# A change to a kernel

A Trainium2 kernel in raw Bass. Each change is traced through the code before it is run; then its result is given, and at the end why.

## The inputs

From the reference program:

~~~python
D_MODEL = 2048
BATCH = 1
SEQ = 256
DEPTH = 1
CHUNK = 64
Q_BLOCK = 128
SB_HEADS = 8
SB_HEAD_DIM = 128
SB_WIDTH = SB_HEADS * SB_HEAD_DIM
SGU_GROUPS = 8
SGU_GROUP_DIM = 128
SGU_WIDTH = SGU_GROUPS * SGU_GROUP_DIM
SGU_LEN = 128
D_FF = 4 * D_MODEL
IN_COLS = 3 * SB_WIDTH + 2 * SGU_WIDTH + 2 * D_MODEL
EPS = 1e-6
GRID_W = 64
CTX_LEN = 256
D_MIX = D_MODEL
HEAD_DIM = 128
NA_WIDTH = D_MIX // 2
NA_HEADS = NA_WIDTH // HEAD_DIM
NA_KH = 8
NA_KW = 16
FN_WIDTH = D_MIX // 4
FN_GROUPS = 4
FN_GROUP_DIM = FN_WIDTH // FN_GROUPS
HY_WIDTH = D_MIX - NA_WIDTH - FN_WIDTH
HY_ORDER = 2
HY_BANDS = 16
HY_EMB = 1 + 2 * HY_BANDS
HY_FILTER_HIDDEN = 64
HY_FAST_DECAY = 0.3
HY_SLOW_DECAY = 1.5
HY_TARGET = 1e-2
HY_MIN_DECAY = math.log(HY_TARGET) / HY_SLOW_DECAY
HY_MAX_DECAY = math.log(HY_TARGET) / HY_FAST_DECAY
CONV_W = 3
D_FF_2 = 11 * D_MODEL // 4
D_IN = 3 * NA_WIDTH + FN_WIDTH + (HY_ORDER + 1) * HY_WIDTH
N_MOD = 6
_drawn_inputs = setup_inputs
def setup_inputs(seed=0):
    out = dict(first_inputs(seed))
    for name, value in second_inputs(seed + 1).items():
        if name != "x":
            out[name + "_2"] = value
    return out
def setup_inputs(seed=0):
    import zlib
    import numpy as np
    out = dict(_drawn_inputs(seed))
    spreads = {}
    factors = {'g_q': 7.911,
     'g_k': 7.71,
     'sgu_ln_g': 3.755,
     'sgu_ln_b': 8.0,
     'b_spatial': 3.613,
     'ada_b_2': 3.287,
     'norm1_g_2': 8.0,
     'norm2_g_2': 8.0,
     'na_rpb_2': 64.0,
     'hy_conv_b_2': 33.996,
     'hy_b1_2': 8.0,
     'hy_b2_2': 8.0,
     'hy_freq_2': 8.0,
     'hy_bias_2': 8.0,
     'mix_norm_g_2': 29.558,
     'ffn_conv_b_2': 23.864,
     'final_norm_g_2': 7.538}
    for name, (base, spread) in spreads.items():
        noise = np.random.default_rng([zlib.crc32(name.encode()), seed]).standard_normal(out[name].shape)
        drawn = base * np.exp(spread * noise) if base else spread * noise
        out[name] = jnp.asarray(drawn.astype(out[name].dtype))
    for name, factor in factors.items():
        out[name] = (out[name] * factor).astype(out[name].dtype)
    return out
~~~

## The kernel

This version passes the check below. Parts that the changes do not touch are left out, as marked.

~~~python
import math
import numpy as np
import concourse.bass as bass
from concourse import mybir
from contextlib import ExitStack
P = 128
T = 256
TT = T // P
D = 2048
KC = D // P
NB = 512
FT = NB // P
SLOTS = 4
HEADS = 8
DH = 128
CHUNK = 64
GRID_W, NA_KH, NA_KW = 64, 8, 16
ROWS = T // GRID_W
FNG = 4
HW = 512
HT = HW // P
D_FF1, D_FF2 = 8192, 5632
STEPS1, STEPS2 = D_FF1 // NB, D_FF2 // NB
N_MOD = 6
# ... lines 25 to 28 left out
COLS = {}
# ... lines 30 to 33 left out
    COLS[_name] = (_n, _w)
    _n += _w
NCOLS = _n
# ... lines 37 to 44 left out
C_IN2 = C_FF1_TAIL + 3 * SLOTS
C_OUT2 = C_IN2 + 10 * SLOTS
# ... lines 47 to 51 left out
Q_IN2 = Q_FF1_TAIL + 9
# ... lines 53 to 61 left out
ADA_GROUPS = N_MOD * KC // FT
# ... lines 63 to 67 left out
T_BIAS, T_ATT2 = 17, 21
# ... lines 69 to 72 left out
class Place:
    def __init__(self, base, i=None, per=0):
        self.base, self.i, self.per = base, i, per
    def plus(self, n):
        return Place(self.base + n, self.i, self.per)
    def value(self, mul=1, plus=0):
        v = self.base * mul + plus
        return v if self.i is None else self.i * (self.per * mul) + v
    def turns(self, n, plus=0, mul=1):
        v = (self.base // n + plus) * mul
        return v if self.i is None else self.i * (self.per // n * mul) + v
    def since(self, n):
        return self.i is not None or self.base >= n
    @property
    def slot(self):
        return self.base % 2
class Chain:
    def __init__(self, eng, sem):
        self.eng, self.sem, self.n = eng, sem, 0
    def did(self, ins):
        ins.then_inc(self.sem, 1)
        self.n += 1
# ... lines 95 to 108 left out
def build_program(nc, d, out):
# ... lines 110 to 114 left out
    with ExitStack() as ctx:
        def at(name, shape, offset, dt=f32):
            return nc.alloc_sbuf_tensor_at(name, shape, dt, offset=base + offset)
        def sem(name):
            return ctx.enter_context(nc.semaphore(name))
        K = 1024
# ... lines 121 to 130 left out
        CON = 128 * K + 288
        cols = at("cols", [P, NCOLS], CON)
# ... lines 133 to 143 left out
        AR = small + 5664
# ... lines 145 to 170 left out
        t1 = 112 * K + 192
# ... lines 172 to 190 left out
        q2 = at("q2", [P, HEADS, T], AR)
        k2 = at("k2", [P, HEADS, T], AR + 8 * K)
        v2 = at("v2", [P, TT, 1024], AR + 16 * K)
        kc2 = at("kc2", [P, HEADS, T], AR + 24 * K)
        vc2 = at("vc2", [P, TT, 1024], AR + 32 * K)
        CH = at("CH", [P, KC, T], AR + 40 * K, f32r)
        CL = at("CL", [P, KC, T], AR + 56 * K, f32r)
        bia = at("bia", [P, TT, HEADS * ROWS, GRID_W], AR + 40 * K)
        hyC = at("hyC", [P, 12, T], AR + 56 * K)
        fX = at("fX", [P, TT, 512], AR + 68 * K)
        fY = at("fY", [P, FNG, T], AR + 68 * K)
        S2 = at("S2", [P, 2, 2 * T], t1)
# ... lines 203 to 211 stand in the diff
        YS = at("YS", [P, 4, HW], AR + 48 * K)
# ... lines 213 to 225 stand in the diff
        fT = [at("fT0", [P, TT, HT, P], AR + 40 * K), at("fT1", [P, TT, HT, P], t1 + 4 * K)]
        PS = ctx.enter_context(nc.psum_tensor("PS", [P, 8, 512], f32))
        def acc_ws(s):
            return PS[:, 2 * s:2 * s + 2, :].rearrange("p b (h t) -> p (b h) t", t=T)
        def acc_as(s):
            return PS[:, 2 * s:2 * s + 2, :]
        def bank(n):
            return PS[:, n, :]
        def ctx_as(n):
            return PS[:, 4 + 2 * (n % 2):6 + 2 * (n % 2), :]
# ... lines 236 to 247 left out
        acc_free = [sem("acc_free0"), sem("acc_free1")]
# ... lines 249 to 257 left out
        ada_acc = sem("ada_acc")
        ada_sum = sem("ada_sum")
        act_own = sem("act_own")
        dve_own = sem("dve_own")
        names = (
            "cols_in mats_in eps_set ln_in cx_in bias_in four_in e_in mlp_in mlp3_in gi_in outs norm_sq norm_sum "
            "norm_rt last_x idle_set in_sq norm_h ctx_sq qk_sqd qk_sum qk_rt q_done z_done zs_done zneg_done l_done lk_done cum_done "
# ... lines 265 to 271 stand in the diff
        block = ctx.enter_context(nc.Block())
        @block.sync
        def _(sp):
            def load(c, src):
                if c.since(SLOTS):
                    sp.wait_ge(hi_done, c.value(2, -6))
                    sp.wait_ge(lo_done, c.value(2, -6))
                sp.dma_start(RAW[:, c.base % SLOTS], src).then_inc(raw_in[c.base % SLOTS], 16)
# ... lines 280 to 288 left out
            def load_x(n):
                sp.dma_start(X[:, 4 * n:4 * n + 4, :], xq[n]).then_inc(x_in[n], 16)
            sp.dma_start(cols[:, :], d["cols"]).then_inc(sm["cols_in"], 16)
            load_x(0)
            def load_piece1(c):
                a, n = divmod(c - T_ADA, S_ADA)
                if 0 <= a < ADA_GATE and n in ADA_AT[a]:
                    n = ADA_AT[a].index(n)
                    order = 8 * a + n
                    if order >= 2:
                        sp.wait_ge(ada1_acc, 4 * order - 4)
                    if a == 5:
                        sp.wait_ge(sm["s_done"], 4)
# ... lines 302 to 304 left out
            for c in range(C_FF1):
# ... lines 306 to 314 left out
                if c == 0:
                    sp.dma_start(RAW[:, 0, 0:HF], src[:, 0:HF, :]).then_inc(w_first, 16)
                    sp.dma_start(RAW[:, 0, HF:FT], src[:, HF:FT, :]).then_inc(raw_in[0], 16)
# ... lines 318 to 322 left out
                if c == 2:
                    load_x(3)
                    sp.dma_start(mats[:, :, :], d["mats"]).then_inc(sm["mats_in"], 16)
                if c == 7:
                    for dst, name in ((lng[:, :], "ln_g"), (lnb[:, :], "ln_b"),
                                      (bsp[:, :, :], "b_sp"), (wsp[:, :, :], "w_sp")):
                        sp.dma_start(dst, d[name]).then_inc(sm["ln_in"], 16)
                load_piece1(c - 2)
            def load_piece(a, n, order):
                if order.since(2):
                    sp.wait_ge(ada_acc, order.value(2, -2))
# ... lines 334 to 348 left out
            sp.wait_ge(pe_half, 2 * C_FF1)
            sp.dma_start(CX[:, :, :], d["ctx"].rearrange("(k p) t -> p k t", p=P)).then_inc(sm["cx_in"], 16)
            ff1_step(Place(0), True)
            ff1_step(Place(1))
            with sp.Fori(0, FF1_ITERS) as i:
                ff1_step(Place(2, i, 2))
                ff1_step(Place(3, i, 2))
            for s in range(3 * SLOTS):
                g, r = divmod(s, SLOTS)
                load(Place(C_FF1_TAIL + s), cut(w_ff1, r, (STEPS1 - 1) * NB) if g == 0 else
                     w_ff2[STEPS1 - 3 + g][:, :, r * NB:(r + 1) * NB])
                if s < 2:
                    load_piece(Place(ADA_GROUPS - 3), s + 6, Place(8 * (STEPS1 - 2) + s - 2))
                for n in range(16):
                    if ADA_TAIL[n] == s - 1:
# ... lines 364 to 388 stand in the diff
                out2_load(t)
            def ff2_step(j):
                c, _ = ff2_place(j)
                wide(c, w_up, j.value(NB, NB))
                wide(c.plus(SLOTS), w_up, j.value(NB, D_FF2 + NB))
                down(c.plus(2 * SLOTS), w_down, j)
            wide(Place(C_FF2), w_up, 0)
# ... lines 396 to 401 left out
            for n in range(4):
                sp.wait_ge(sm["norm_h"], QUARTERS[N_LAST] + n + 1)
                sp.dma_start(out.rearrange("(k p) t -> p k t", p=P)[:, 4 * n:4 * n + 4, :],
                             NT[:, 4 * n:4 * n + 4, :]).then_inc(sm["outs"], 16)
            sp.wait_ge(sm["outs"], 64)
        @block.scalar
        def _(act):
            own = Chain(act, act_own)
            A = nc.scalar.activation
            def logs_and_exps():
                act.preload_act_table_set("natural_log_exp_and_others")
            def high_half(c, h):
                if c.i is None and c.base == 0:
                    act.wait_ge(raw_in[0] if h else w_first, 16)
                elif h == 0:
                    act.wait_ge(raw_in[c.base % SLOTS], c.turns(SLOTS, 1, 16))
# ... lines 418 to 420 left out
                A(WH[:, c.base % 2, hs], RAW[:, c.base % SLOTS, hs], ACT.Copy).then_inc(hi_done, 1)
            def high(c):
                high_half(c, 0)
                high_half(c, 1)
            def done(c):
                act.wait_ge(pe_half, c.value(2, 2))
            def evac(c, q, dst, fn, ws=True, scale=1.0):
                done(c)
                A(dst, acc_ws(q.slot) if ws else acc_as(q.slot), fn, scale=scale).then_inc(acc_free[q.slot], 1)
# ... lines 430 to 451 left out
            def last_squares(dst, q, before):
                for k in range(4):
                    if k < 3:
                        act.wait_ge(sm["last_x"], before + k + 1)
                    else:
                        act.wait_ge(acc_free[q.slot], q.turns(2, 1))
                    A(dst[:, 12 + k, :], X[:, 12 + k, :], ACT.Square).then_inc(sm["norm_sq"], 1)
# ... lines 459 to 503 left out
            for n in (2, 3):
                A(NT[:, 4 * n:4 * n + 4, :], X[:, 4 * n:4 * n + 4, :], ACT.Square).then_inc(sm["in_sq"], 1)
# ... lines 506 to 543 left out
            def attention_step(h, t):
                if t == 1:
# ... lines 546 to 548 left out
                    A(zs[:, :], bank(4)[:, 0:384], ACT.Copy, scale=SCALE).then_inc(sm["zs_done"], 1)
# ... lines 550 to 552 left out
                    A(zneg[:, :], zneg[:, :], ACT.Ln, bias=1.0).then_inc(sm["l_done"], 1)
# ... lines 554 to 558 left out
                if t == 5:
                    act.wait_ge(sm["pv_done"], h + 1)
                    A(qT[:, h, :], bank(5)[:, 0:T], ACT.Copy).then_inc(sm["o_done"], 1)
            def branch_high(n):
                done(Place(C_OAB - 4 + n))
                if n == 0:
                    act.wait_ge(sm["o_done"], HEADS)
                    act.wait_ge(sm["s_done"], 4)
                split_high(XH, (qT if n < 2 else uT)[:, 4 * (n % 2):4 * (n % 2) + 4, :], n)
            def residual_high(n):
                q = Place(Q_OUT1 + n)
                act.wait_ge(acc_free[q.slot], q.turns(2, 1))
                gain_high("g_ff", n)
            for c in range(6, C_OAB):
# ... lines 573 to 582 left out
                if T_QK <= c < T_QK + 16 and (c - T_QK) % 4 == 0:
                    n = (c - T_QK) // 4
                    q = Place(n)
                    act.wait_ge(acc_free[q.slot], q.turns(2, 1))
# ... lines 587 to 629 left out
            def hidden_high(q, j):
                act.wait_ge(acc_free[q.slot], q.turns(2, 1))
                if j.since(1):
                    act.wait_ge(sm["hid_lo"], j.value())
                A(HH[:, j.base % 2], FR[:, :, :], ACT.Square).then_inc(sm["hid_hi"], 1)
                A(FQ[:, :, :], FR[:, :, :], ACT.Square).then_inc(sm["relu_sq"], 1)
            def context_norm(step, s):
                if step == 0 and 1 <= s < 5:
# ... lines 638 to 640 left out
                    A(CSQ[:, 4 * n:4 * n + 4, :], CX[:, 4 * n:4 * n + 4, :], ACT.Square).then_inc(sm["ctx_sq"], 1)
# ... lines 642 to 668 left out
            def project2_out(n):
                c, q = Place(C_IN2 + 4 * n + 3), Place(Q_IN2 + n)
                t4 = slice(4 * (n % 2), 4 * (n % 2) + 4)
                c5 = slice((n % 2) * NB, (n % 2 + 1) * NB)
                if n < 2:
                    evac(c, q, k2[:, t4, :], ACT.Copy)
                    A(kc2[:, t4, :], ctx_ws(n), ACT.Copy).then_inc(sm["ctx_free"], 1)
                elif n < 4:
                    evac(c, q, v2[:, :, c5], ACT.Copy, ws=False)
                    A(vc2[:, :, c5], ctx_as(n), ACT.Copy).then_inc(sm["ctx_free"], 1)
                elif n < 6:
                    evac(c, q, q2[:, t4, :], ACT.Copy, scale=SCALE)
                elif n == 6:
                    evac(c, q, fX[:, :, :], ACT.Copy, ws=False)
            def attention2_step(t):
                u = t - T_ATT2 - 2
                if 0 <= u < 2 * HEADS:
                    b = u % 2
                    act.wait_ge(sm["sm_done"], u + 1)
                    if u >= 2:
                        act.wait_ge(sm["tp_done"], u - 1)
                    A(P2[:, b, :], S2[:, b, :], ACT.Exp, bias=smx[:, b, 0:1],
                      accum_out=smx[:, b, 1:2]).then_inc(sm["exp_done"], 1)
                u = t - T_ATT2 - 6
                if 0 <= u < 2 * HEADS and u % 2:
# ... lines 694 to 710 stand in the diff
                    A(hdn1[:, :], sr[0:64, 0, :], ACT.Sin).then_inc(sm["mlp_sin"], 1)
# ... lines 712 to 717 stand in the diff
                    .then_inc(sm["fq_done"], 1)
            def fourier_ends():
                act.wait_ge(sm["fq_done"], 2)
                A(fY[:, :, 0:T:P], fQ[:, :, 0:T:P], ACT.Copy).then_inc(sm["fy_ends"], 1)
            def spectrum(n):
                act.wait_ge(sm["ks_ps"], n + 1)
                A(KS[:, n // 4, n % 4, :], bank(n % 2), ACT.Copy).then_inc(sm["ks_done"], 1)
            def to_tokens(o):
                for t in range(TT):
                    act.wait_ge(sm["zt_ps"], TT * o + t + 1)
                    A(zt[:, t, :], bank(2 + t), ACT.Copy).then_inc(sm["zt_done"], 1)
            def group_high(norm, n):
                act.wait_ge(sm["norm_h"], QUARTERS[norm] + n - {N_A: 0, N_F: 2, N_H: 3}[norm] + 1)
                split_high(XH, SM[:, 4 * n:4 * n + 4, :], n)
# ... lines 732 to 750 stand in the diff
            for n in range(4):
                spectrum(n)
            group_high(N_A, 0)
            group_high(N_A, 1)
            for n in range(4, 8):
                spectrum(n)
            root(N_F, 512)
            to_tokens(1)
            group_high(N_F, 2)
            high(Place(C_OUT2 + 2))
            high(Place(C_OUT2 + 3))
# ... lines 762 to 768 left out
            def hidden_gate(c, q, j):
# ... lines 770 to 772 left out
                A(GS[:, :, :], acc_ws(q.slot), ACT.Copy).then_inc(acc_free[q.slot], 1)
# ... lines 774 to 776 left out
            def hidden_high2(q, j):
                act.wait_ge(acc_free[q.slot], q.turns(2, 1))
                A(HH[:, j.base % 2], FQ[:, :, :], ACT.Copy).then_inc(sm["hid_hi"], 1)
# ... lines 780 to 807 left out
        def _(dve):
            own = Chain(dve, dve_own)
            V = nc.vector
            stt, tt, ts = V.scalar_tensor_tensor, V.tensor_tensor, V.tensor_scalar
# ... lines 812 to 819 left out
            def low(c):
                low_half(c, 0)
                low_half(c, 1)
            def done(c):
                dve.wait_ge(pe_half, c.value(2, 2))
            def settled(ins):
                own.did(ins)
                own.settle()
            def quarter(x, n):
                return x[:, 4 * n:4 * n + 4, :]
            def folded(dst, n):
                k = 4 * n
                settled(tt(dst[:, k:k + 2, :], dst[:, k:k + 2, :], dst[:, k + 2:k + 4, :], ALU.add))
                tt(dst[:, k, :], dst[:, k, :], dst[:, k + 1, :], ALU.add).then_inc(sm["norm_sq"], 1)
# ... lines 834 to 837 left out
            def add_squares(dst, n, part):
                settled(tt(quarter(dst, 0), quarter(dst, 0), quarter(dst, n), ALU.add))
                if part:
                    folded(dst, 0)
# ... lines 842 to 940 left out
            def scaled_out(g):
                done(Place(4 * g + 3))
                tt(quarter(qT, g), acc_ws(g), rt_in[:, :].unsqueeze(1).to_broadcast([P, FT, T]), ALU.mult)\
                    .then_inc(acc_free[g], 1)
# ... lines 945 to 1004 left out
            def mod_out(a):
                dve.wait_ge(sm["mt_done"], a.value(1, 1))
                n = a.value(FT)
                for v in range(2 if a.i is None and a.base < ADA_GATE else 1):
                    dst = mod[:, n:n + FT, v] if a.i is None else mod[:, bass.ds(n, FT), v]
                    ins = V.reduce_sum(dst, bank(column_bank(a) + v).rearrange("p (f c) -> p f c", c=P), AX.X)
                ins.then_inc(sm["mod_done"], 1)
# ... lines 1012 to 1086 left out
            def residual(g):
                q = Place(Q_OUT1 + g)
                done(Place(C_OUT1 + 4 * g + 3))
                tt(quarter(X, g), acc_ws(q.slot), quarter(X, g), ALU.add).then_inc(acc_free[q.slot], 1)
            def residual_squares(c0, q0, g, residual):
                residual(g)
                q = Place(q0 + g)
                dve.wait_ge(acc_free[q.slot], q.turns(2, 1))
# ... lines 1095 to 1116 left out
            def relu_scaled(c, q, j):
# ... lines 1118 to 1121 left out
                stt(FR[:, :, :], acc_ws(q.slot), 0.0, rt_ff1.unsqueeze(1).to_broadcast([P, FT, T]), ALU.max, ALU.mult)\
                    .then_inc(acc_free[q.slot], 1)
# ... lines 1124 to 1129 left out
            def down_out(q, c, s):
                done(c)
                tt(quarter(X, s), acc_ws(q.slot), quarter(X, s), ALU.add).then_inc(acc_free[q.slot], 1)
# ... lines 1133 to 1135 left out
            def add_ada_bias(n0, n1):
                dve.wait_ge(sm["mod_done"], n1 // FT)
                for a in range(2 if n0 == 0 else 1):
                    own.did(tt(mod[:, n0:n1, a], mod[:, n0:n1, a], col("ada_b", n0, n1 - n0), ALU.add))
                own.settle()
# ... lines 1141 to 1154 left out
            def add_piece(a, n, order):
                dve.wait_ge(ada_in[order.base % 2], order.turns(2, 1, 16))
# ... lines 1157 to 1165 left out
                if n == 7:
                    dve.wait_ge(ada_acc, order.value(2, 2))
                    acc = adac[:, a.base % 2, :, :]
                    tt(acc[:, 0, :], acc[:, 0, :], acc[:, 1, :], ALU.add).then_inc(ada_sum, 1)
# ... lines 1170 to 1193 left out
            def complete(q, n, part):
                dve.wait_ge(acc_free[q.slot], q.turns(2, 1))
# ... lines 1196 to 1229 left out
            def attention2_step(t):
                u = t - T_ATT2 - 1
                if 0 <= u < 2 * HEADS:
                    b, h, tile = u % 2, u // 2, u % 2
                    dve.wait_ge(sm["sc_done"], u + 1)
                    if u >= 2:
                        dve.wait_ge(sm["exp_done"], u - 1)
                    if u == 0:
                        dve.wait_ge(sm["bias_in"], 16)
                    own.did(tt(S2[:, b, 0:T].rearrange("p (r c) -> p r c", c=GRID_W),
                               bank(4 + b)[:, 0:T].rearrange("p (r c) -> p r c", c=GRID_W),
                               bia[:, tile, ROWS * h:ROWS * h + ROWS, :], ALU.add))
                    own.did(V.tensor_copy(S2[:, b, T:2 * T], bank(4 + b)[:, T:2 * T]))
                    own.settle()
                    settled(V.reduce_max(smx[:, b, 3:4], S2[:, b, :], AX.X))
                    ts(smx[:, b, 0:1], smx[:, b, 3:4], -1.0, None, ALU.mult).then_inc(sm["sm_done"], 1)
                u = t - T_ATT2 - 2
                if 0 <= u < 2 * HEADS:
                    b = u % 2
                    dve.wait_ge(sm["exp_done"], u + 1)
                    settled(V.reciprocal(smx[:, b, 2:3], smx[:, b, 1:2]))
                    ts(P2[:, b, :], P2[:, b, :], smx[:, b, 2:3], None, ALU.mult).then_inc(sm["pn_done"], 1)
                u = t - T_ATT2 - 4
                if 0 <= u < 2 * HEADS:
                    h, tile = u // 2, u % 2
                    dve.wait_ge(sm["tp_done"], u + 1)
                    if h >= 2:
                        dve.wait_ge(sm["pv2_done"], h - 1)
                    V.tensor_copy(PT[:, h % 2, :, tile * P:(tile + 1) * P],
                                  bank(6).rearrange("p (k q) -> p k q", q=P)).then_inc(sm["pt_done"], 1)
            def short_conv(m, tap):
                q = Place(Q_IN2 + 7 + m)
                src = acc_ws(q.slot)
                done(Place(C_IN2 + 4 * (7 + m) + 3))
                for k in range(4):
                    n = 4 * m + k
                    w = col("hy_w", 12 * (1, 0, 2)[tap] + n)
                    if tap == 0:
                        ins = ts(hyC[:, n, :], src[:, k, :], w, col("hy_b", n), ALU.mult, ALU.add)
                    elif tap == 1:
                        ins = stt(hyC[:, n, 1:T], src[:, k, 0:T - 1], w, hyC[:, n, 1:T], ALU.mult, ALU.add)
                    else:
                        ins = stt(hyC[:, n, 0:T - 1], src[:, k, 1:T], w, hyC[:, n, 0:T - 1], ALU.mult, ALU.add)
                if tap < 2:
# ... lines 1274 to 1287 stand in the diff
            def sine_argument(n):
# ... lines 1289 to 1328 stand in the diff
                    dve.wait_ge(sm["hf_done"], n)
                b = 4 + 2 * (n % 2)
                ins = tt(hSD[:, o, :, t, :], PS[:, b:b + 2, :], dec[:, t, :].unsqueeze(1).to_broadcast([P, 2, HW]),
                         ALU.mult)
                if t == 0:
# ... lines 1334 to 1339 stand in the diff
                dve.wait_ge(sm["ks_done"], 4 * o + 4)
                dve.wait_ge(sm["hf_done"], 4)
                if o:
                    dve.wait_ge(sm["ys_done"], o)
                    dve.wait_ge(sm["fold_done"], o + 1)
                re, im = PS[:, 4:6, :], PS[:, 6:8, :]
                own.did(tt(pp[:, 0], re, KS[:, o, 0:2, :], ALU.mult))
                own.did(tt(pp[:, 1], im, KS[:, o, 2:4, :], ALU.mult))
                own.settle()
                settled(tt(YS[:, 0:2, :], pp[:, 0], pp[:, 1], ALU.subtract))
# ... lines 1350 to 1352 left out
                tt(YS[:, 2:4, :], pp[:, 0], pp[:, 1], ALU.add).then_inc(sm["ys_done"], 1)
            def gated_output(o):
                dve.wait_ge(sm["ys_done"], o + 1)
# ... lines 1356 to 1368 left out
                dve.wait_ge(sm["yi_ps"], o + 1)
# ... lines 1370 to 1373 left out
                if o == 0:
# ... lines 1375 to 1378 left out
                    tt(fT[1][:, 1], zT2[:, 0], zT2[:, 1], ALU.subtract).then_inc(sm["fold_done"], 1)
                else:
                    own.did(tt(gate[:, :, 0:P], tmp[:, 0], gate[:, :, 0:P], ALU.mult))
                    tt(gate[:, :, P:T], tmp[:, 1, :, P - 1::-1], gate[:, :, P:T], ALU.mult).then_inc(sm["hz_done"], 1)
# ... lines 1383 to 1387 left out
            dve.wait_ge(sm["fy_done"], 1)
# ... lines 1389 to 1397 left out
            dve.wait_ge(sm["zf_ps"], 2)
# ... lines 1399 to 1403 left out
            dve.wait_ge(sm["hz_done"], 1)
# ... lines 1405 to 1411 left out
            def residual2(g):
# ... lines 1413 to 1419 left out
                ins.then_inc(acc_free[q.slot], 1)
# ... lines 1421 to 1430 left out
            def gate_conv(q, j, s):
                w = lambda n, k: cw[:, 4 * k + n:4 * k + n + 1]
                if s == 0:
                    c0 = j.value(4 * FT, COLS["ff_w"][0])
                    src = cols[:, c0:c0 + 4 * FT] if j.i is None else cols[:, bass.ds(c0, 4 * FT)]
                    V.tensor_copy(cw[:, :], src).then_inc(sm["cw_done"], 1)
                    dve.wait_ge(acc_free[q.slot], q.turns(2, 1))
                    dve.wait_ge(sm["cw_done"], j.value(1, 1))
                    for k in range(FT):
                        ins = ts(CV[:, k, :], GS[:, k, :], w(1, k), w(3, k), ALU.mult, ALU.add)
                    ins.then_inc(sm["conv_a"], 1)
                if s == 1:
                    dve.wait_ge(sm["conv_a"], j.value(1, 1))
                    for k in range(FT):
                        ins = stt(CV[:, k, 1:T], GS[:, k, 0:T - 1], w(0, k), CV[:, k, 1:T], ALU.mult, ALU.add)
                    ins.then_inc(sm["conv_b"], 1)
                if s == 2:
                    dve.wait_ge(sm["conv_b"], j.value(1, 1))
# ... lines 1449 to 1451 left out
            def gated(q, c, j):
# ... lines 1453 to 1455 left out
                tt(FQ[:, :, :], acc_ws(q.slot), CV[:, :, :], ALU.mult).then_inc(acc_free[q.slot], 1)
            def down_out2(q, c, s, last=False):
# ... lines 1458 to 1463 left out
                ins.then_inc(acc_free[q.slot], 1)
# ... lines 1465 to 1507 left out
        def _(pe):
            MM = nc.tensor.matmul
# ... lines 1510 to 1513 left out
            def use(q):
                if q.since(2):
                    pe.wait_ge(acc_free[q.slot], q.turns(2))
# ... lines 1517 to 1589 left out
            def spatial_gating(n):
                pe.wait_ge(sm["mix_done"], TT + 1)
# ... lines 1592 to 1606 left out
            def attention_step(h, t):
# ... lines 1608 to 1615 left out
                if t == 2:
# ... lines 1617 to 1620 left out
                    MM(bank(5)[:, P:T], ones, lk[:, T:384], start=False, stop=True).then_inc(sm["cum_done"], 1)
                if t == 4:
                    pe.wait_ge(sm["am_done"], h + 1)
                    if h == 0:
                        for n in range(2):
                            pe.wait_ge(acc_free[n], 3)
# ... lines 1627 to 1699 left out
            def beside_context(n, s):
                if s == 0 and n >= 2:
                    pe.wait_ge(sm["ctx_free"], n - 1)
                if s == 0 and n == 1:
                    pe.wait_ge(sm["norm_rt"], N_MIX_IN + 1)
                    pe.wait_ge(sm["mod_done"], ADA_GROUPS)
# ... lines 1706 to 1715 left out
            def attention2_step(t):
                u = t - T_ATT2
                if 0 <= u < 2 * HEADS:
                    b, h, tile = u % 2, u // 2, u % 2
                    if u >= 2:
                        pe.wait_ge(sm["sm_done"], u - 1)
                    elif u == 0:
                        pe.wait_ge(sm["ctx_free"], 4)
                    if u % 8 == 0:
                        q = Place(Q_IN2 + 4 + u // 8)
                        pe.wait_ge(acc_free[q.slot], q.turns(2, 1))
                    qs = q2[:, h, tile * P:(tile + 1) * P]
                    MM(bank(4 + b)[:, 0:T], qs, k2[:, h, :], start=True, stop=True)
                    MM(bank(4 + b)[:, T:2 * T], qs, kc2[:, h, :], start=True, stop=True).then_inc(sm["sc_done"], 1)
                u = t - T_ATT2 - 5
# ... lines 1731 to 1736 stand in the diff
                    for k in range(4):
                        ins = MM(bank(7)[:, 0:T], (v2 if k < 2 else vc2)[:, k % 2, c], PT[:, h % 2, k, :],
                                 start=k == 0, stop=k == 3)
                    ins.then_inc(sm["pv2_done"], 1)
                u = t - T_ATT2 - 3
                if 0 <= u < 2 * HEADS:
                    b = u % 2
                    pe.wait_ge(sm["pn_done"], u + 1)
                    if u >= 1:
                        pe.wait_ge(sm["pt_done"], u)
                    for k in range(4):
                        ins = nc.tensor.transpose(bank(6)[:, k * P:(k + 1) * P], P2[:, b, k * P:(k + 1) * P], ident)
                    ins.then_inc(sm["tp_done"], 1)
            pe.wait_ge(x_lo, 4 * E_CTX + 4)
            beside_context(0, 0)
            norm_sum(N_MIX_IN, SQ)
            beside_context(0, 1)
            for t in range(10 * SLOTS):
                n, s = divmod(t, SLOTS)
                if t == 2:
# ... lines 1757 to 1762 stand in the diff
            def fourier_tokens(n):
                if n >= 2:
                    pe.wait_ge(sm["fu_done"], n - 1)
                for t in range(TT):
# ... lines 1767 to 1785 stand in the diff
                pe.wait_ge(sm["fu_done"], n + 1)
                for m in range(2):
                    t = slice(0, P + 1) if m == 0 else slice(P + 1, T)
                    c0 = n % 2 * T
                    ins = MM(bank(6 + n // 2)[:, c0 + t.start:c0 + t.stop], fcd[:, m, :], fU[:, n, t],
                             start=True, stop=True)
                if n % 2:
                    ins.then_inc(sm["fy_ps"], 1)
            def to_tokens(o):
                pe.wait_ge(sm["fold_done"], o + 1)
                for t in range(TT):
# ... lines 1797 to 1812 stand in the diff
                if n >= 2:
                    pe.wait_ge(sm["ks_done"], n - 1)
                for t in range(TT):
                    ins = MM(bank(n % 2), Ef[:, 4 * t + m, :], hSD[:, o, m // 2, t, :],
                             start=t == 0, stop=t == 1)
                ins.then_inc(sm["ks_ps"], 1)
            def forward(o):
                pe.wait_ge(sm["zt_done"], TT * (o + 1))
                if o == 0:
                    pe.wait_ge(sm["hf_done"], 4)
                for w in range(4):
                    ins = MM(bank(4 + w), Ef[:, 8 + w, :], zt[:, w // 2, :], start=True, stop=True)
                ins.then_inc(sm["zf_ps"], 1)
            def inverse(o):
                pe.wait_ge(sm["ys_done"], o + 1)
                for k in range(HT):
                    for w in range(4):
                        ins = MM(bank(2 + 2 * o + w // 2)[:, k * P:(k + 1) * P], YS[:, w, k * P:(k + 1) * P],
                                 Gi[:, w, :], start=w % 2 == 0, stop=w % 2 == 1)
                ins.then_inc(sm["yi_ps"], 1)
# ... lines 1833 to 1848 stand in the diff
            for n in range(1, 4):
                spectrum(n)
            forward(0)
            for n in range(4, 8):
                spectrum(n)
            pe.wait_ge(sm["ks_done"], 7)
            norm_sum(N_F, SM)
# ... lines 1856 to 1869 left out
            pe.wait_ge(sm["hz_done"], 1)
# ... lines 1871 to 1922 left out
def lay_out(v):
# ... lines 1924 to 1934 left out
    parts = dict(g_mix=columns(v["g_mix"]), g_q=columns(v["g_q"]), g_k=columns(v["g_k"]), g_ff=columns(v["g_ff"]),
# ... lines 1936 to 1939 left out
                 mlp=twice(np.stack([v["hy_b1_2"][0], v["hy_b2_2"][0], v["hy_freq_2"][0]], 1)))
# ... lines 1941 to 1947 left out
    rows = [[[NA_KH - 1 + r - (2 * t + half) for r in range(ROWS)] for t in range(TT)] for half in range(2)]
# ... lines 1949 to 1968 left out
~~~

## The check

Each version is built for the chip and then run in the instruction-level simulator with its race detector on. The run must end, and the outputs must be finite and agree with the reference within bounds. A version can fail by a data race, a semaphore race, a deadlock, NaN or inf, wrong values, a read of memory that it has not written, or a refusal by the build. The simulator fills memory that was never written with NaN and refuses most reads of bytes that still belong to an earlier tile. The race detector takes semaphore waits and drains, with what follows from them, as order. Queue order serves between TensorE's matmuls and transposes, except in the row-tile case below; on another engine it does not order a compute instruction's write after an earlier compute instruction's read, whatever the distance. It also counts as data races, when nothing orders them, two engines on one PSUM bank and 32-partition quadrant, reads included; two matmuls from different row tiles of one tiling mode into one bank and quadrant; and two Pool instructions in which different Q7 cores both read or both write the same 16 partitions, the cores being counted from each operand's start partition. A wait on an engine's compute instruction covers its earlier compute instructions. Most reads of SBUF or PSUM bytes last written under another tensor's name are refused, padding included.

## Change 1, to the kernel above

~~~diff
--- before.py
+++ after.py
@@ -203,9 +203,9 @@
         P2 = at("P2", [P, 2, 2 * T], t1 + 4 * K)
         PT = at("PT", [P, 2, 4, T], t1 + 8 * K)
         SM = at("SM", [P, KC, T], AR + 8 * K)
-        fcl = at("fcl", [P, TT, T], 80 * K + 192)
-        fcd = at("fcd", [P, 2, P], 84 * K + 192)
-        fU = at("fU", [P, FNG, T], 88 * K + 192)
+        fcl = at("fcl", [P, TT, T], 100 * K + 192)
+        fcd = at("fcd", [P, 2, P], 102 * K + 192)
+        fU = at("fU", [P, FNG, T], t1)
         fQ = at("fQ", [P, FNG, T], t1 + 8 * K)
         KS = at("KS", [P, 2, 4, HW], AR + 24 * K)
         zt = at("zt", [P, TT, HW], AR + 44 * K)
@@ -213,13 +213,13 @@
         hSD = at("hSD", [P, 2, 2, TT, HW], 80 * K + 192)
         dec = at("dec", [P, TT, HW], 96 * K + 192)
         Ef = at("Ef", [P, 12, P], 104 * K + 192)
-        pz = at("pz", [33, T], 85 * K + 192)
-        w1h = at("w1h", [33, 64], 86 * K + 192)
-        w2h = at("w2h", [64, 2, 64], 86 * K + 192 + 512)
-        w3h = at("w3h", [P, 2, HW], t1)
-        hdn1 = at("hdn1", [64, T], AR + 52 * K)
-        hdn2 = at("hdn2", [P, 2, T], AR + 53 * K)
+        pz = at("pz", [33, T], AR + 8 * K)
+        w1h = at("w1h", [33, 64], AR + 9 * K)
+        w2h = at("w2h", [64, 2, 64], AR + 9 * K + 512)
+        hdn1 = at("hdn1", [64, T], AR + 10 * K)
         sr = at("sr", [P, 2, T], AR + 24 * K)
+        hdn2 = at("hdn2", [P, 2, T], AR + 26 * K)
+        w3h = at("w3h", [P, 2, HW], AR + 28 * K)
         pp = at("pp", [P, 2, 2, HW], t1)
         zT2 = at("zT2", [P, TT, HT, P], t1 + 8 * K)
         Gi = at("Gi", [P, 4, P], t1 + 12 * K)
@@ -265,7 +265,7 @@
             "la_done a_done am_done pv_done o_done ln_var ln_root mix_done sgu_ps s_done b_free merged csig_done "
             "csil_done mt_done mod_done relu_sq hid_hi hid_lo ctx_free sc_done sm_done exp_done "
             "pn_done tp_done pt_done pv2_done a2_done fu_ps fu_done fy_ps fq_done fy_ends fy_done mlp_ps mlp_arg mlp_sin hf_ps "
-            "hf_done fold_done ks_ps ks_done zt_ps zt_done zf_ps ys_done yi_ps hz_done mix_sq cw_done conv_a conv_b "
+            "hf_done fold_done ks_ps ks_done zt_ps zt_done zf_ps ys_done yi_ps hz_done mix_sq dec_in cw_done conv_a conv_b "
             "conv_done gelu_done").split()
         sm = {n: sem(n) for n in names}
         HF = FT // 2
@@ -364,25 +364,28 @@
                         load_piece(Place(ADA_GROUPS - 2 + n // 8), n % 8, Place(8 * (STEPS1 - 2) + n))
             for n, n0 in enumerate(IN2_COLS):
                 wide(Place(C_IN2 + 4 * n), w_in2, n0)
+                if n == 6:
+                    sp.wait_ge(sm["sc_done"], 4)
+                    sp.dma_start(pz[:, :], d["pz"]).then_inc(sm["mlp_in"], 16)
+                    sp.dma_start(w1h[:, :], d["hy_w1"]).then_inc(sm["mlp_in"], 16)
+                    for m in range(2):
+                        sp.dma_start(w2h[:, m, :], d["hy_w2"]).then_inc(sm["mlp_in"], 16)
             def out2_load(t):
                 g, r = OUT2_ORDER[t]
                 load(Place(C_OUT2 + t), cut(w_out2, r, g * NB))
-            for t in range(SLOTS):
+            out2_load(0)
+            sp.wait_ge(sm["sc_done"], 2 * HEADS)
+            w3 = d["hy_w3"].rearrange("p (o m n) -> m p o n", m=2, n=HW)
+            for m in range(2):
+                sp.dma_start(w3h[64 * m:64 * m + 64, :, :], w3[m]).then_inc(sm["mlp3_in"], 16)
+            for t in range(1, SLOTS):
                 out2_load(t)
             sp.wait_ge(pe_half, 2 * (C_OUT2 - 2))
-            sp.dma_start(pz[:, :], d["pz"]).then_inc(sm["mlp_in"], 16)
-            sp.dma_start(w1h[:, :], d["hy_w1"]).then_inc(sm["mlp_in"], 16)
-            for m in range(2):
-                sp.dma_start(w2h[:, m, :], d["hy_w2"]).then_inc(sm["mlp_in"], 16)
             sp.dma_start(fcl[:, :, :], d["fcl"]).then_inc(sm["four_in"], 16)
             sp.dma_start(fcd[:, :, :], d["fcd"]).then_inc(sm["four_in"], 16)
             sp.wait_ge(pe_half, 2 * C_OUT2)
-            sp.dma_start(dec[:, :, :], d["dec"]).then_inc(sm["e_in"], 16)
+            sp.dma_start(dec[:, :, :], d["dec"]).then_inc(sm["dec_in"], 16)
             sp.dma_start(Ef[:, :, :], d["ef"]).then_inc(sm["e_in"], 16)
-            sp.wait_ge(sm["tp_done"], 2 * HEADS)
-            w3 = d["hy_w3"].rearrange("p (o m n) -> m p o n", m=2, n=HW)
-            for m in range(2):
-                sp.dma_start(w3h[64 * m:64 * m + 64, :, :], w3[m]).then_inc(sm["mlp3_in"], 16)
             sp.wait_ge(sm["pv2_done"], HEADS)
             sp.dma_start(Gi[:, :, :], d["gi"]).then_inc(sm["gi_in"], 16)
             for t in range(SLOTS, 4 * SLOTS):
@@ -694,17 +697,6 @@
                     h = u // 2
                     act.wait_ge(sm["pv2_done"], h + 1)
                     A(q2[:, h, :], bank(7)[:, 0:T], ACT.Copy).then_inc(sm["a2_done"], 1)
-            for t in range(4, 10 * SLOTS):
-                high(Place(C_IN2 + t))
-                if t % 4 == 1 and t < 33:
-                    project2_out((t - 5) // 4)
-                if t == T_BIAS:
-                    done(Place(C_IN2 + 15))
-                    act.dma_start(bia[:, :, :, :], d["bias"]).then_inc(sm["bias_in"], 16)
-                attention2_step(t)
-            def fourier_tokens(n):
-                act.wait_ge(sm["fu_ps"], n + 1)
-                A(fU[:, n, :], bank(n % 2)[:, 0:T], ACT.Copy).then_inc(sm["fu_done"], 1)
             def sine(n):
                 act.wait_ge(sm["mlp_arg"], n + 1)
                 if n == 0:
@@ -712,6 +704,27 @@
                 else:
                     A(hdn2[:, 0, :], sr[:, 0, :], ACT.Sin)
                     A(hdn2[:, 1, :], sr[:, 0, :], ACT.Sin, scale=col("mlp", 3)).then_inc(sm["mlp_sin"], 1)
+            def mixed_squares(n):
+                act.wait_ge(sm["a2_done"], 4 * n + 4)
+                A(SM[:, 4 * n:4 * n + 4, :], q2[:, 4 * n:4 * n + 4, :], ACT.Square).then_inc(sm["mix_sq"], 1)
+            for t in range(4, 10 * SLOTS):
+                if t == T_ATT2:
+                    logs_and_exps()
+                high(Place(C_IN2 + t))
+                if t % 4 == 1 and t < 33:
+                    project2_out((t - 5) // 4)
+                if t == T_BIAS:
+                    done(Place(C_IN2 + 15))
+                    act.dma_start(bia[:, :, :, :], d["bias"]).then_inc(sm["bias_in"], 16)
+                if t in (30, 35):
+                    sine(t // 35)
+                    logs_and_exps()
+                if t == 37:
+                    mixed_squares(0)
+                attention2_step(t)
+            def fourier_tokens(n):
+                act.wait_ge(sm["fu_ps"], n + 1)
+                A(fU[:, n, :], bank(n % 2)[:, 0:T], ACT.Copy).then_inc(sm["fu_done"], 1)
             def fourier_channels(n):
                 act.wait_ge(sm["fy_ps"], n + 1)
                 A(fQ[:, 2 * n:2 * n + 2, :], bank(6 + n).rearrange("p (g t) -> p g t", t=T), ACT.Copy)\
@@ -732,19 +745,12 @@
             high(Place(C_OUT2))
             for t in (40, 41, 42):
                 attention2_step(t)
-            act.wait_ge(sm["a2_done"], HEADS)
-            for n in range(2):
-                A(SM[:, 4 * n:4 * n + 4, :], q2[:, 4 * n:4 * n + 4, :], ACT.Square).then_inc(sm["mix_sq"], 1)
-            fourier_tokens(0)
-            sine(0)
-            fourier_tokens(1)
-            fourier_tokens(2)
-            fourier_tokens(3)
+            mixed_squares(1)
+            for n in range(FNG):
+                fourier_tokens(n)
             fourier_channels(0)
-            sine(1)
             fourier_channels(1)
             fourier_ends()
-            logs_and_exps()
             root(N_A, 1024)
             to_tokens(0)
             high(Place(C_OUT2 + 1))
@@ -1274,14 +1280,6 @@
                     settled(ins)
                 else:
                     ins.then_inc(acc_free[q.slot], 1)
-            for t in range(4, 10 * SLOTS):
-                low(Place(C_IN2 + t))
-                if t == 4:
-                    mod_out(Place(ADA_GROUPS - 1))
-                    add_ada_bias(2 * KC, N_MOD * KC)
-                attention2_step(t)
-                if t >= 33 and (t - 33) % 4 < 3:
-                    short_conv((t - 33) // 4, (t - 33) % 4)
             C1, C2 = 6.28125, 0.0019340515136718750
             C3 = 2 * math.pi - C1 - C2
             ROUND = 1.5 * 2 ** 23
@@ -1289,40 +1287,26 @@
                 dve.wait_ge(sm["mlp_ps"], n + 1)
                 if n:
                     dve.wait_ge(sm["mlp_sin"], 1)
-                else:
-                    dve.wait_ge(sm["sm_done"], 2 * HEADS)
                 rows = slice(0, P if n else 64)
                 a, r = sr[rows, 0, :], sr[rows, 1, :]
-                settled(ts(a, bank(4)[rows, 0:T], cols[rows, COLS["mlp"][0] + n:COLS["mlp"][0] + n + 1],
+                settled(ts(a, bank(7)[rows, T:2 * T], cols[rows, COLS["mlp"][0] + n:COLS["mlp"][0] + n + 1],
                            cols[rows, COLS["mlp"][0] + 2:COLS["mlp"][0] + 3], ALU.add, ALU.mult))
                 settled(ts(r, a, 1 / (2 * math.pi), ROUND, ALU.mult, ALU.add))
                 settled(ts(r, r, ROUND, None, ALU.subtract))
                 for c in (C1, C2, C3):
                     settled(stt(a, r, -c, a, ALU.mult, ALU.add))
                 ts(a, a, 3.1415925, -3.1415925, ALU.min, ALU.max).then_inc(sm["mlp_arg"], 1)
-            low(Place(C_OUT2))
-            attention2_step(40)
-            dve.wait_ge(sm["sm_done"], 2 * HEADS)
-            done_conv = Place(Q_IN2 + 7)
-            dve.wait_ge(acc_free[done_conv.slot], done_conv.turns(2, 1))
-            near, far = hyC[:, 0:HT, 0:P], hyC[:, 0:HT, T - 1:P - 1:-1]
-            own.did(tt(fT[0][:, 0], near, far, ALU.add))
-            tt(fT[0][:, 1], near, far, ALU.subtract).then_inc(sm["fold_done"], 1)
-            sine_argument(0)
-            short_conv(2, 0)
-            short_conv(2, 1)
-            sine_argument(1)
-            short_conv(2, 2)
-            dve.wait_ge(sm["mix_sq"], 2)
-            add_squares(SM, 1, True)
-            dve.wait_ge(sm["fq_done"], 2)
-            parts = PS[:, 6:8, :].rearrange("p b (g t) -> p (b g) t", t=T)
-            tt(fY[:, :, 1:P], parts[:, :, 1:P], fQ[:, :, P + 1:T], ALU.add)
-            tt(fY[:, :, P + 1:T], parts[:, :, P - 1:0:-1], fQ[:, :, T - 1:P:-1], ALU.subtract)\
-                .then_inc(sm["fy_done"], 1)
-            dve.wait_ge(sm["e_in"], 32)
-            dve.wait_ge(sm["fu_done"], FNG)
-            for n in range(4):
+            for t in range(4, 10 * SLOTS):
+                low(Place(C_IN2 + t))
+                if t == 4:
+                    mod_out(Place(ADA_GROUPS - 1))
+                    add_ada_bias(2 * KC, N_MOD * KC)
+                if t in (29, 33):
+                    sine_argument(t // 33)
+                attention2_step(t)
+                if t >= 33 and (t - 33) % 4 < 3:
+                    short_conv((t - 33) // 4, (t - 33) % 4)
+            def filtered(n):
                 o, t = n // 2, n % 2
                 dve.wait_ge(sm["hf_ps"], n + 1)
                 if n:
@@ -1334,6 +1318,28 @@
                     settled(ins)
                     ins = tt(hSD[0:1, o, 0, 0, :], hSD[0:1, o, 0, 0, :], hSD[0:1, o, 1, 0, :], ALU.add)
                 ins.then_inc(sm["hf_done"], 1)
+            low(Place(C_OUT2))
+            attention2_step(40)
+            dve.wait_ge(sm["sm_done"], 2 * HEADS)
+            done_conv = Place(Q_IN2 + 7)
+            dve.wait_ge(acc_free[done_conv.slot], done_conv.turns(2, 1))
+            near, far = hyC[:, 0:HT, 0:P], hyC[:, 0:HT, T - 1:P - 1:-1]
+            own.did(tt(fT[0][:, 0], near, far, ALU.add))
+            tt(fT[0][:, 1], near, far, ALU.subtract).then_inc(sm["fold_done"], 1)
+            short_conv(2, 0)
+            short_conv(2, 1)
+            dve.wait_ge(sm["dec_in"], 16)
+            filtered(0)
+            short_conv(2, 2)
+            dve.wait_ge(sm["mix_sq"], 2)
+            add_squares(SM, 1, True)
+            dve.wait_ge(sm["fq_done"], 2)
+            parts = PS[:, 6:8, :].rearrange("p b (g t) -> p (b g) t", t=T)
+            tt(fY[:, :, 1:P], parts[:, :, 1:P], fQ[:, :, P + 1:T], ALU.add)
+            tt(fY[:, :, P + 1:T], parts[:, :, P - 1:0:-1], fQ[:, :, T - 1:P:-1], ALU.subtract)\
+                .then_inc(sm["fy_done"], 1)
+            for n in range(1, 4):
+                filtered(n)
             low(Place(C_OUT2 + 1))
             def products(o):
                 dve.wait_ge(sm["zf_ps"], o + 1)
@@ -1731,6 +1737,8 @@
                 if 0 <= u < 2 * HEADS and u % 2:
                     h = u // 2
                     pe.wait_ge(sm["pt_done"], u + 1)
+                    if t in (29, 33):
+                        pe.wait_ge(sm["mlp_arg"], t // 33 + 1)
                     if h:
                         pe.wait_ge(sm["a2_done"], h)
                     c = slice(h * DH, (h + 1) * DH)
@@ -1757,6 +1765,12 @@
                     sum_columns(Place(ADA_GROUPS - 1))
                 if 2 <= t < 4 * SLOTS:
                     beside_context(n, s)
+                if t == 28:
+                    pe.wait_ge(sm["mlp_in"], 64)
+                    MM(bank(7)[0:64, T:2 * T], w1h[:, :], pz[:, :], start=True, stop=True).then_inc(sm["mlp_ps"], 1)
+                if t == 32:
+                    pe.wait_ge(sm["mlp_sin"], 1)
+                    MM(bank(7)[:, T:2 * T], w2h[:, :, :], hdn1[:, :], start=True, stop=True).then_inc(sm["mlp_ps"], 1)
                 attention2_step(t)
                 wide(Place(C_IN2 + t), Place(Q_IN2 + n), s, tok if n in (2, 3, 6) else ws,
                      E_NORM3 if n == 0 else None)
@@ -1767,19 +1781,27 @@
                     ins = MM(bank(n % 2)[:, 0:T], fX[:, t, n * P:(n + 1) * P], fcl[:, t, :],
                              start=t == 0, stop=t == 1)
                 ins.then_inc(sm["fu_ps"], 1)
+            def filters(n):
+                o, t = n // 2, n % 2
+                if n == 1:
+                    pe.wait_ge(sm["fy_done"], 1)
+                if n >= 2:
+                    pe.wait_ge(sm["hf_done"], n - 1)
+                for m in range(2):
+                    ins = MM(bank(4 + 2 * (n % 2) + m), hdn2[:, m, t * P:(t + 1) * P], w3h[:, o, :],
+                             start=True, stop=True)
+                ins.then_inc(sm["hf_ps"], 1)
             for t in (40, 41):
                 attention2_step(t)
-            pe.wait_ge(sm["mlp_in"], 64)
-            pe.wait_ge(sm["sm_done"], 2 * HEADS)
-            MM(bank(4)[0:64, 0:T], w1h[:, :], pz[:, :], start=True, stop=True).then_inc(sm["mlp_ps"], 1)
             pe.wait_ge(sm["four_in"], 32)
             pe.wait_ge(acc_free[0], Q_OUT2 // 2)
-            fourier_tokens(0)
-            fourier_tokens(1)
-            fourier_tokens(2)
-            pe.wait_ge(sm["mlp_sin"], 1)
-            MM(bank(4)[:, 0:T], w2h[:, :, :], hdn1[:, :], start=True, stop=True).then_inc(sm["mlp_ps"], 1)
-            fourier_tokens(3)
+            for n in range(FNG):
+                fourier_tokens(n)
+                if n == 1:
+                    pe.wait_ge(sm["sm_done"], 2 * HEADS)
+                    pe.wait_ge(sm["mlp_sin"], 2)
+                    pe.wait_ge(sm["mlp3_in"], 32)
+                    filters(0)
             pe.wait_ge(sm["pt_done"], 2 * HEADS)
             pe.wait_ge(sm["a2_done"], HEADS)
             for n in range(FNG):
@@ -1797,16 +1819,6 @@
                     for k in range(HT):
                         ins = nc.tensor.transpose(bank(2 + t)[:, k * P:(k + 1) * P], fT[o][:, t, k, :], ident)
                     ins.then_inc(sm["zt_ps"], 1)
-            def filters(n):
-                o, t = n // 2, n % 2
-                if n == 1:
-                    pe.wait_ge(sm["fy_done"], 1)
-                if n >= 2:
-                    pe.wait_ge(sm["hf_done"], n - 1)
-                for m in range(2):
-                    ins = MM(bank(4 + 2 * (n % 2) + m), hdn2[:, m, t * P:(t + 1) * P], w3h[:, o, :],
-                             start=True, stop=True)
-                ins.then_inc(sm["hf_ps"], 1)
             def spectrum(n):
                 o, m = n // 4, n % 4
                 pe.wait_ge(sm["hf_done"], 2 * o + 2)
@@ -1833,16 +1845,13 @@
             def out2(t, early=False):
                 g, r = OUT2_ORDER[t]
                 wide(Place(C_OUT2 + t), Place(Q_OUT2 + g), r, e=E_OUT2 if early else None)
-            pe.wait_ge(sm["mlp_sin"], 2)
-            pe.wait_ge(sm["mlp3_in"], 32)
-            filters(0)
             filters(1)
             pe.wait_ge(sm["fu_done"], FNG)
             norm_sum(N_A, SM)
             pe.wait_ge(acc_free[1], Q_OUT2 // 2)
             to_tokens(0)
             filters(2)
-            pe.wait_ge(sm["e_in"], 32)
+            pe.wait_ge(sm["e_in"], 16)
             spectrum(0)
             filters(3)
             pe.wait_ge(sm["norm_rt"], N_A + 1)
~~~

### Trace

1. Hunks in order.
- Buffers: `fcl`, `fcd`, `fU` move to 100K+192, 102K+192 and `t1`. `pz`, `w1h`, `w2h`, `hdn1` move to AR+8K through AR+11K. `hdn2` moves to AR+26K and `w3h` to AR+28K.
- Names: `dec_in` is added.
- sync: the `mlp_in` loads follow the n == 6 weights behind `sc_done` 4. The `w3h` loads go behind `sc_done` 16. `dec` signals `dec_in`.
- scalar: `sine` moves to t = 30 and 35, `mixed_squares(0)` to t = 37, and table preloads move.
- vector: `sine_argument` moves to t = 29 and 33 and reads `bank(7)[rows, T:2 * T]`. `filtered(0)` moves ahead of `short_conv(2, 2)`, and the waits on `e_in` and `fu_done` go.
- tensor: the two MLP matmuls move to t = 28 and 32 in bank 7. `pv` gains a `mlp_arg` wait. `filters(0)` moves between the Fourier tokens. `e_in` drops to 16.

2. Do the moved static buffers overlap? `hSD` is 16 KiB, 80K to 96K (all +192), and `dec` runs 96K to 100K. `fcl` is 2 KiB, 100K to 102K, `fcd` is 1 KiB to 103K, and `Ef` starts at 104K. They are disjoint. `fU` is 4 KiB at `t1`, over `S2`. The last Exp read of `S2` precedes the last `a2_done` on the same engine, and `mixed_squares(1)` waits `a2_done` 8 before `fourier_tokens` writes `fU`, so that write is ordered.

3. Are the key bytes free when the MLP inputs land? `k2` holds one head per KiB from AR+8K. `pz` covers head 0, and `w1h`/`w2h` cover head 1. `sp.wait_ge(sm["sc_done"], 4)` means u = 0..3, which is heads 0 and 1. `hdn1` covers head 2, whose last score is u = 5 at t = 26. The t = 28 matmul follows it and reaches scalar through `mlp_ps` and `mlp_arg`. All are clear.

4. `kc2` starts at AR+24K. `sr` takes heads 0 and 1, `hdn2` heads 2 and 3, `w3h` heads 4 to 7. `sr` is written after `mlp_ps` 1 (heads 0..2 scored). `hdn2` is written after `mlp_ps` 2, at t = 32, when u = 10 has issued. `w3h` waits `sc_done` 16. `KS` overlays the same 8 KiB: `spectrum(0)` writes the `sr` bytes, and `spectrum(1)` writes the `hdn2` bytes only after `filters(3)`, which precedes it on the tensor queue. Ordered.

5. `SM` quarter 0 is AR+8K to AR+12K, over `pz`, `w1h`, `w2h` and `hdn1`. Scalar's `sine(1)` at t = 35 waited `mlp_arg` 2, which follows `mlp_ps` 2, the last read of those bytes. The t = 37 squares are safe. Their `a2_done` 4 was issued at scalar t = 34 (27 + 7).

6. Do the new waits form a cycle? Sync waits `sc_done` 4, issued at tensor t = 24, after the loads for n == 6 have been issued. Tensor at t = 29 waits `mlp_arg` 1. Vector produces it after `low(29)`, which needs no matmul group later than 27 to free its slot. Tensor at t = 32 waits `mlp_sin` 1 from scalar t = 30, which is likewise reachable. At t = 33, `mlp_arg` 2 needs `mlp_ps` 2 from t = 32. No cycle appears.

7. `filtered(0)` now waits `hf_ps` 1 before `short_conv(2, 2)`, and `filters(0)` follows the `acc_free[0]` wait. Could that accumulator be the one `short_conv(2, 2)` frees? In the old order `sine_argument(1)` also preceded `short_conv(2, 2)` and needed `mlp_ps` 2, issued after the same `acc_free[0]` wait. That order ended, so the slot is the other one. Banks 4 and 5 are released by `sm_done` 16.

8. Now bank 7. T_ATT2 is 21. Tensor's `pv` uses u = t − 26 with u odd: h = 0 at t = 27, h = 1 at t = 29, h = 2 at t = 31. Scalar's evacuation uses u = t − 27: h = 0 at t = 28, h = 2 at t = 32. It reads `bank(7)[:, 0:T]` on all 128 partitions after `pv2_done` h + 1.

9. The first MLP matmul is at tensor t = 28, before `attention2_step(28)`: `pe.wait_ge(sm["mlp_in"], 64)` and then `MM(bank(7)[0:64, T:2 * T], ...)`. The columns differ from `0:T`, but the bank is the same and the quadrants 0 and 1 are shared. Trainium's PSUM page says accesses by two engines to one bank and quadrant collide even at disjoint columns, with no arbitration. Is scalar's h = 0 read ordered before this write?

10. Tensor's first wait on that read is `pe.wait_ge(sm["a2_done"], h)` with h = 1, inside `pv` at t = 29, after the matmul. `mlp_in` comes from sync behind `sc_done` 4 and carries nothing of the evacuation. At t = 27 tensor waits `sm_done` 5, `pt_done` 2, `pn_done` 4 and `pt_done` 3, all vector events, with no path back from the evacuation. The body of `wide` is left out. Group 27 needs `high(C_IN2 + 27)`, but scalar evacuates h = 0 only after `high(C_IN2 + 28)`. No operand for group 27 depends on that evacuation.

11. The other direction: does the evacuation wait for the MLP matmul? Scalar at t = 28 waits `sm_done` 6 and `tp_done` 4 for Exp, then `pv2_done` 1. `sm_done` 6 follows the u = 5 score at t = 26. `tp_done` 4 and `pv2_done` 1 come from tensor t = 27. `high(C_IN2 + 28)` may wait for the slot of group 26, but group 28's matmuls need that very `high`, so it cannot wait past them. Nothing reaches the t = 28 MLP matmul. The pair is unordered both ways.

12. The second matmul repeats it. Tensor at t = 32 waits `mlp_sin` 1, signalled by scalar at t = 30, while the h = 2 read is scalar t = 32. The write covers all four quadrants of bank 7.

13. The vector reader is better placed. `sine_argument(0)` follows `low(29)`, which takes its difference from `high(29)`; scalar issued that after its t = 28 read. Exact waits of `low` are left out. The added `mlp_arg` wait in `pv` orders vector's read before the next `pv`. It does not order scalar's evacuation against the MLP matmul.

14. Weighing: the buffer overlays and the new waits hold up. The certain fault is bank 7, where the MLP matmul at t = 28 and scalar's evacuation of head 0 have no ordering path, and the pair recurs at t = 32. A detector that goes by semaphore order should see it whatever the timing. The forecast is a PSUM bank conflict, a data race, met before any value is compared.

Verdict before the run: it fails with a data race (chance of passing: 6 in 100).

### Result

The version failed with a data race.

~~~text
PsumBankConflict: PSUM bank conflict (core 0): PE WRITE(PS) and the earlier Activation READ(PS) both use PSUM bank 7, partitions 0-31, and nothing orders them: the earlier instruction is Activation instruction #744 and engine PE is only synchronized with Activation instructions through #740.
Prior Instruction I-3106 : ACT Activation wait:S[pv2_done]>=1 out=[dt.float32@q2_105_set:[[2048, 128], [1, 256]]] in=[dt.float32@PS_set+3584:[[4096, 128], [1, 256]], 0, 1, 0] func=ActivationFunctionType.Copy  update:S[a2_done]++1
Current Instruction I-18983 :  PE Matmult wait:S[mlp_in]>=64 out=[dt.float32@PS_set+3840:[[4096, 64], [1, 256]]] in=[dt.float32@pz_130_set:[[256, 33], [1, 256]], dt.float32@w1h_131_set:[[64, 33], [1, 64]]] start_tensor_calc=True stop_tensor_calc=True tile_size=(64, 64) tile_position=(0, 0)  update:S[mlp_ps]++1
~~~

## Trying a fix

Step 10 found this: I-18983, waiting only `mlp_in` 64, writes bank 7 unordered against I-3106, Activation #744, which signals `a2_done` 1; PE is synchronized only through #740. Step 12's repeat has the same slip. Tensor must wait `a2_done` 1 and 3 before the two matmuls.

~~~diff
--- before.py
+++ after.py
@@ -1768,7 +1768,9 @@
                 if t == 28:
                     pe.wait_ge(sm["mlp_in"], 64)
+                    pe.wait_ge(sm["a2_done"], 1)
                     MM(bank(7)[0:64, T:2 * T], w1h[:, :], pz[:, :], start=True, stop=True).then_inc(sm["mlp_ps"], 1)
                 if t == 32:
                     pe.wait_ge(sm["mlp_sin"], 1)
+                    pe.wait_ge(sm["a2_done"], 3)
                     MM(bank(7)[:, T:2 * T], w2h[:, :, :], hdn1[:, :], start=True, stop=True).then_inc(sm["mlp_ps"], 1)
                 attention2_step(t)
~~~

Each matmul now follows the latest scalar read of bank 7. Heads 0 and 2 are evacuated at scalar t = 28 and 32, whose printed waits need tensor work only through t = 27 and 31, so no cycle appears. The existing `mlp_arg` waits protect the vector reads from the next `pv`. The remaining risk is a hidden overlap, chiefly `fcl` and `fcd` at their new offsets, whose earlier occupants are not printed. A pass is likely. Chance of passing: 81 in 100.

The patched version passed the check.

The pass confirms that the two waits leave no race and no deadlock that the check finds; the patched version was not run on a chip. The patch cures the fault: each wait is on the increment made by scalar's read itself. It gives up overlap of tensor's t = 28 and t = 32 work with those evacuations. The second wait was not tested alone.

## Why change 1 failed

The rule is that of the Trainium skill's page "PSUM — Partial Sum Buffer": a TensorE write and a ScalarE read must not be in one bank and quadrant at the same time, whatever the columns. Before the change, the MLP matmuls wrote bank 4 after `sm_done` 2 * HEADS and never met scalar's evacuation of bank 7.

A chip is exposed too: by that page an overlap raises `PSUM_COLLISION` and the read mostly gets wrong data, though whether the two overlap is timing (not run).

The trace in hindsight. The forecast was right. Steps 9 to 11 decided it, and they hold: at t = 28 only the `mlp_in` 64 wait stands before the matmul, while the wait for `a2_done` 1 comes at t = 29.

Step 12's second pair stands in the code but not in the message; the patched version closes it with `a2_done` 3.

Steps 6, 10, 11 and 13 lean on bodies left out wholly or in part: `wide`, `low_half` and `high_half`. The message settles step 10's part. The passing run found no deadlock or overlay fault in the places that steps 2 to 7 closed.

To carry over. When a matmul is moved into the unused columns of a PSUM bank that another engine still evacuates, check that waits order the matmul, one way or the other, with each evacuation that shares a quadrant of that bank with it; a wait that tensor meets only after the matmul, here one step later, does not put the matmul behind the evacuation.
